# A change to a kernel

A Trainium2 kernel in raw Bass. Each change is traced through the code before it is run; then its result is given, and at the end why.

## The inputs

From the reference program:

~~~python
D_MODEL = 1024
BATCH = 1
SEQ = 256
DEPTH = 2
HEAD_DIM = 64
D_RNN = D_MODEL // 2
H_RNN = D_RNN // HEAD_DIM
RNN_BLOCK = D_RNN // H_RNN
CONV_W = 4
RG_C = 8.0
H_FOX = (D_MODEL // 2) // HEAD_DIM
FOX_W = H_FOX * HEAD_DIM
H_SB = D_MODEL // HEAD_DIM
SB_W = H_SB * HEAD_DIM
D_FF = 11 * D_MODEL // 4
Q_BLOCK = 128
RMS_EPS = 1e-6
N_EVEN = (DEPTH + 1) // 2
N_ODD = DEPTH // 2
HY_IN = 2 * D_RNN + 3 * FOX_W + H_FOX
HY_MIX = D_RNN + FOX_W
GRID_W = 64
CTX_LEN = 256
A_HEADS = 8
A_KV_HEADS = 2
A_WINDOW = 128
A_BLOCK = 128
B_HEADS = 8
NA_ROWS = 8
NA_COLS = 16
QA_W = A_HEADS * HEAD_DIM
KVA_W = A_KV_HEADS * HEAD_DIM
QKVB_W = B_HEADS * HEAD_DIM
EVEN_SPLITS = (QA_W, QA_W + KVA_W, QA_W + 2 * KVA_W, QA_W + 2 * KVA_W + QKVB_W, QA_W + 2 * KVA_W + 2 * QKVB_W)
EVEN_IN = QA_W + 2 * KVA_W + 3 * QKVB_W
EVEN_OUT = (A_HEADS + B_HEADS) * HEAD_DIM
C_HEADS = 16
C_Q_RANK = 384
C_KV_RANK = 256
C_NOPE = 64
C_ROPE = 32
C_V = 64
C_IN = C_Q_RANK + C_KV_RANK + C_ROPE
def setup_inputs(seed=0):
    out = dict(first_inputs(seed))
    for name, value in second_inputs(seed + 1).items():
        if name != "x":
            out[name + "_2"] = value
    return out
def setup_inputs(seed=0):
    import zlib
    import numpy as np
    out = dict(_drawn_inputs(seed))
    spreads = {}
    factors = {'rg_conv_b': 2.921,
     'rg_gate_b': 8.0,
     'fox_qk_norm': 4.707,
     'norm_mix_2': 8.0,
     'a_q_norm_2': 8.0,
     'a_k_norm_2': 8.0,
     'a_sink_2': 8.0,
     'b_q_norm_2': 8.0,
     'b_k_norm_2': 8.0,
     'b_rpb_2': 8.0,
     'o_qa_norm_2': 8.0,
     'o_kva_norm_2': 7.807,
     'o_qn_nope_2': 8.0,
     'o_qn_rope_2': 8.0,
     'o_kn_nope_2': 8.0,
     'o_kn_rope_2': 8.0}
    for name, (base, spread) in spreads.items():
        noise = np.random.default_rng([zlib.crc32(name.encode()), seed]).standard_normal(out[name].shape)
        drawn = base * np.exp(spread * noise) if base else spread * noise
        out[name] = jnp.asarray(drawn.astype(out[name].dtype))
    for name, factor in factors.items():
        out[name] = (out[name] * factor).astype(out[name].dtype)
    return out
~~~

## The kernel

This version passes the check below. Parts that the changes do not touch are left out, as marked.

~~~python
from contextlib import ExitStack
import numpy as np
import concourse.bass as bass
from concourse import mybir
ALU = mybir.AluOpType
ACT = mybir.ActivationFunctionType
F32 = mybir.dt.float32
F32R = mybir.dt.float32r
AX_X = mybir.AxisListType.X
P = 128
D = 1024
DC = D // P
T = 256
TJ = 2 * T
# ... lines 15 to 20 left out
EPS = 1e-6
# ... lines 22 to 45 left out
def build(nc, ap):
    with ExitStack() as ctx:
        def sb(name, shape, dt=F32):
            return ctx.enter_context(nc.sbuf_tensor(name, shape, dt))
        def sem(name):
            return ctx.enter_context(nc.semaphore(name))
        x = sb("x_res", [P, DC, TJ])
        hh = sb("h_hi", [P, DC, TJ], F32R)
        hl = sb("h_lo", [P, DC, TJ], F32R)
        raw = [sb(f"raw{i}", [P, SLOT]) for i in range(2)]
        wh = [sb(f"w_hi{i}", [P, SLOT], F32R) for i in range(2)]
        wl = [sb(f"w_lo{i}", [P, SLOT], F32R) for i in range(2)]
        scr = sb("scratch", [P, 4096])
        small = sb("small", [P, 64])
        vecs = sb("vecs", [P, NV])
        base_c = sb("base_c", [P, 2 * P + 2])
        mods = sb("mods", [P, 96, 2])
        gmod = sb("gmod", [P, 6, DC])
        cond_s = sb("cond_silu", [P, DC, 32])
        ada_part = sb("ada_part", [P, T])
        n_blk = sb("norm_blk", [P, 6 * T])
# ... lines 67 to 72 stand in the diff
        raw_a = nc.alloc_sbuf_tensor_at("raw_ada", [P, SLOT], F32, offset=at - 4 * SLOT)
        ya_hi = nc.alloc_sbuf_tensor_at("y_high", [P, 4, TJ], F32R, offset=at - 4 * SLOT)
        g_both = nc.alloc_sbuf_tensor_at("g_both", [P, 2, 8192], F32R, offset=at)
        gh, gl = g_both[:, 0, :], g_both[:, 1, :]
        arena = nc.alloc_sbuf_tensor_at("arena", [P, 16384], F32, offset=at)
        assert int(nc.sbuf_base) <= at - 4 * SLOT
        psum = ctx.enter_context(nc.psum_tensor("psum", [P, 8, 512], F32))
# ... lines 80 to 94 left out
        cs = Carve(scr)
        s_buf, p_buf, pt_buf = cs(2, 512), cs(3, 512), cs(2, 512)
        row_t = cs(512)
        cs2 = Carve(scr)
        sq_buf, tmp_buf = cs2(2, 512), cs2(4, 256)
        cs5 = Carve(scr)
        ffn_a, ffn_t, ffn_g, ffn_u = cs5(2, 256), cs5(2, 256), cs5(2, 256), cs5(256)
        cs3 = Carve(scr)
        mlp_r, mlp_g = cs3(512), cs3(512)
        cs4 = Carve(scr)
# ... lines 105 to 120 left out
        e_qk, a_v, b_v = ca(13, TJ), ca(4, P), ca(4, 512)
        b_bias = ca(2, 8, T)
        ac0 = ca.n
        w_mask, col_mask = ca(2, T), ca(T)
        ac1 = ca.n
        ya_lo = nc.alloc_sbuf_tensor_at("y_low", [P, 4, TJ], F32R, offset=at + 4 * ca.n)
        assert ca.n + 4 * TJ <= 16384
        cst = Carve(scr)
# ... lines 129 to 135 stand in the diff
        cm = Carve(arena)
        m_q, m_k, m_v = cm(16, T), cm(16, TJ), cm(4, 1024)
        cd = Carve(creg)
        m_sel, m_bsel, cos_m, sin_m, rot_m = cd(16, 32), cd(16, MQ), cd(T), cd(T), cd(MR)
        NCM = cd.n
        cl5 = Carve(arena)
        lat_c, lat_kv = cl5(3, T), cl5(2, TJ)
# ... lines 143 to 167 left out
        gemm_done = sem("gemm_done")
        bank_free = sem("bank_free")
# ... lines 170 to 189 left out
        e_bias_ready, e_roped = sem("e_bias_ready"), sem("e_roped")
        st_scored, st_shifted, st_exp = sem("st_scored"), sem("st_shifted"), sem("st_exp")
        st_prob, st_turned, st_turn_in = sem("st_prob"), sem("st_turned"), sem("st_turn_in")
        st_out, st_y = sem("st_out"), sem("st_y")
        stored = sem("stored")
        def wait(eng, s, v):
            if isinstance(v, int) and v <= 0:
                return
            eng.wait_ge(s, v)
# ... lines 199 to 210 left out
        class Pos:
# ... lines 212 to 214 left out
            def n(self, name, by=0):
                self.k[name] = self.k.get(name, 0) + by
                return self.k[name]
        LAST_PANEL = sum(n for _, n, _ in weight_plan()) - 1
        def stick_order():
            for g in range(4):
                for m in range(3):
                    yield "proj", (g, m)
                    if g and m != 1:
                        yield "pair", 2 * (g - 1) + m // 2
            for pairs, i in (((6,), 0), ((7,), 1), ((8, 9), 2), ((10,), 3)):
                for k in pairs:
                    yield "pair", k
                yield "out", i
        def fox_jobs():
            for h in range(8):
                r = slice(64 * (h % 2), 64 * (h % 2) + 64)
                for t in range(2):
                    yield dict(q=f_qk[r, h // 2, t * P:(t + 1) * P], k=f_qk[r, 4 + h // 2, :], L=T,
                               scale=HD ** -0.5, fox=(h, t), sink=None, bias=None,
                               v=[f_v[:, b, h * HD:(h + 1) * HD] for b in range(2)], y=(4 + h // 2, T), h=h, t=t)
        def even_steps():
            steps = []
            for kind in "ab":
                for c in range(4):
                    group = 8 * (kind == "b") + 2 * c
                    for t in range(2):
                        steps.append(dict(kind=kind, c=c, base=0, L=TJ, jobs=[(m, t, 0) for m in range(2)],
# ... lines 243 to 246 left out
        E_STEPS = even_steps()
        def even_order():
            def unit(n):
                yield "a", n
                yield "b", n
            for n in range(8):
                yield from unit(n)
                if n in (1, 2, 3, 4, 5, 7):
# ... lines 255 to 290 stand in the diff
                yield "out", q
        def latent_jobs():
            for h in range(16):
                for t in range(2):
                    yield dict(q=m_q[0:MQ, h, t * P:(t + 1) * P], k=m_k[0:MQ, h, :], L=TJ, scale=MQ ** -0.5,
                               bias=None, fox=None, sink=None,
                               v=[m_v[:, b, h * HD:(h + 1) * HD] for b in range(4)], y=(h // 2, 0), h=h, t=t)
        block = ctx.enter_context(nc.Block())
        @block.sync
        def _(sp):
            sp.dma_start(vecs[:], ap["vecs"]).then_inc(vecs_loaded, 16)
            p, off = 0, 0
            for name, n, width in weight_plan():
                panels = ap["weights"][off:off + n * P * width].rearrange("(n p w) -> n p w", p=P, w=width)
                def load(j, s, base=p, panels=panels, width=width):
                    wait(sp, lo_ready, 2 * (base + j - 1))
# ... lines 307 to 309 left out
                for j in range(first):
# ... lines 311 to 316 left out
                    else:
                        sp.dma_start(x[:, :, T:TJ], ap["x_ctx"]).then_inc(ctx_loaded, 16)
# ... lines 319 to 326 left out
            wait(sp, bank_free, FINAL_UNITS + 2)
# ... lines 328 to 330 left out
        def _(pool):
            def ada_load(k):
                wait(pool, ada_done, k)
# ... lines 334 to 342 left out
            pool.wait_ge(gemm_done, EV["hy_in"])
            pool.dma_start(arena[:, fc0:fc1], ap["fox_c"]).then_inc(phase_loaded[0], 16)
            ada_loads(12, 34)
            pool.wait_ge(gemm_done, EV["sb_in"])
            pool.dma_start(arena[:, sc0:sc1], ap["sb_c"]).then_inc(phase_loaded[1], 16)
            pool.dma_start(creg[:, 0:NCE], ap["even_c"]).then_inc(phase_loaded[2], 16)
            ada_loads(34, ADA_PANELS)
            pool.wait_ge(gemm_done, EV["e_in"])
            pool.dma_start(arena[:, ac0:ac1], ap["even_m"]).then_inc(phase_loaded[2], 16)
            pool.dma_start(b_bias.rearrange("p a b c -> p (a b c)"), ap["rpb"]).then_inc(bias_loaded, 16)
            pool.wait_ge(phase_loaded[2], 32)
            pool.wait_ge(bias_loaded, 16)
            for t in range(2):
                nc.gpsimd.tensor_tensor(b_bias[:, t, :, :], b_bias[:, t, :, :],
                                        col_mask.unsqueeze(1).broadcast_to([P, 8, T]), ALU.add).then_inc(e_bias_ready, 1)
            pool.wait_ge(st_y, 9)
            pool.dma_start(creg[:, 0:NCM], ap["latent_c"]).then_inc(phase_loaded[3], 16)
        @block.scalar
        def _(act):
            pos = Pos()
            def hi(s, turn, e, w, between=None):
                act.wait_ge(raw_loaded[s], 16 * turn)
                wait(act, gemm_done, e)
                for n, a in enumerate((slice(0, w // 2), slice(w // 2, w))):
                    nc.scalar.activation(wh[s][:, a], raw[s][:, a], ACT.Copy).then_inc(hi_ready, 1)
# ... lines 368 to 373 left out
            def square(c):
                n = pos.n("sqn", 1)
                wait(act, n_acc_done, 8 * ((n - 1) // 8) + c - 1)
# ... lines 377 to 380 left out
            def square_pair(c, u):
                act.wait_ge(bank_free, u + 3)
                square(c)
                square(c + 1)
            def square_root():
                act.wait_ge(n_summed, pos.n("root", 1))
# ... lines 387 to 406 left out
            def swiglu(i, j):
                n = pos.n("unit") + 2 * i + j
                act.wait_ge(scaled_a, n + 1)
                nc.scalar.activation(ffn_t[:, j, :], ffn_a[:, j, :], ACT.Tanh, scale=0.5).then_inc(tanh_done, 1)
                act.wait_ge(bank_free, pos.u + 2 * i + j + 3)
                nc.scalar.activation(flat(gh, (2 * i + j) * T, T), ffn_g[:, j, :], ACT.Copy).then_inc(g_hi_done, 1)
            def ffn(f, lead):
                stage(11, 2, 1, 2, swiglu, peel=1, lead=lead)
                pos.n("unit", 22)
# ... lines 416 to 428 left out
            def softmax_jobs(jobs):
                base = pos.n("jobs")
                for k in range(len(jobs) + 2):
                    if k < len(jobs):
# ... lines 433 to 435 left out
                        wait(act, turn_done, j - 2)
# ... lines 437 to 443 left out
                    if k >= 2:
# ... lines 445 to 447 left out
                        wait(act, pv_done, j - 1)
                        nc.scalar.activation(pt_buf[:, j % 2, 0:L], psum[:, 4 + j % 2, 0:L],
                                             ACT.Copy).then_inc(turn_in, 1)
                pos.n("jobs", len(jobs))
            def stick_pair(k):
# ... lines 453 to 455 left out
                        nc.scalar.activation(sb_e[:, h % 2, :], sb_e[:, h % 2, :], ACT.Exp, scale=-1.0).then_inc(sb_e_done, 1)
                    for h in (2 * k, 2 * k + 1):
                        act.wait_ge(sb_e_done, 4 * k + 1 + h % 2)
                        nc.scalar.activation(sb_e[:, h % 2, :], sb_e[:, h % 2, :], ACT.Ln, bias=1.0).then_inc(sb_e_done, 1)
                if 1 <= k <= 8:
                    wait(act, sb_o_done, k - 2)
                    for h in (2 * k - 2, 2 * k - 1):
                        act.wait_ge(sb_i_in, h + 1)
                        nc.scalar.activation(sb_w[:, h % 4, :], sb_z[:, h % 4, :], ACT.Exp).then_inc(sb_w_done, 1)
            def step_slot(k):
                if 1 <= k <= len(E_STEPS):
                    act.wait_ge(st_turned, k)
                    wait(act, st_out, k - 2)
                    for m in range(2):
                        nc.scalar.activation(st_pt[:, 2 * ((k - 1) % 2) + m, :], psum[:, 4 + m, :],
                                             ACT.Copy).then_inc(st_turn_in, 1)
                if k < len(E_STEPS):
                    s, z = E_STEPS[k], 8 + 4 * (k % 2)
                    nj = len(s["jobs"])
                    act.wait_ge(st_shifted, k + 1)
                    if s["kind"] == "a":
                        nc.scalar.activation(st_small[:, 32 + z:32 + z + nj], st_small[:, 24 + z:24 + z + nj], ACT.Exp)
                    for n, (m, t, col) in enumerate(s["jobs"]):
                        nc.scalar.activation(st_p[:, 2 * (k % 2) + m, col:col + s["L"]], psum[:, 2 + m, col:col + s["L"]],
                                             ACT.Exp, bias=st_small[:, z + n:z + n + 1],
                                             accum_out=st_small[:, 8 + z + n:9 + z + n]).then_inc(st_exp, 1)
            def even():
                sums = 0
                unit_of = {}
                for what, k in even_order():
                    if what == "a":
                        if k % 2 == 0:
                            hi_next(0, 0, 1, pos.e, SLOT)
                            pos.p += 1
                        unit_of[k] = pos.u
                        pos.u += 1
                        pos.e += 1
                    elif what == "sum":
                        act.wait_ge(bank_free, unit_of[k + (k >= 5)] + 3)
                        wait(act, e_sq_used, sums - 1)
                        nc.scalar.activation(e_sq[:, sums % 2, :], e_qk[:, k, :], ACT.Square).then_inc(e_sq_made, 1)
                        sums += 1
                    elif what == "root":
# ... lines 499 to 502 left out
                    elif what in ("spread", "rope"):
                        pos.u += 1
                        pos.e += 1
                    elif what == "slot":
                        step_slot(k)
                    elif what == "out":
# ... lines 509 to 520 left out
            for f in range(4):
# ... lines 522 to 546 left out
                elif f == 2:
                    for what, k in stick_order():
# ... lines 549 to 552 left out
                        elif what == "out":
# ... lines 554 to 558 left out
            norm(TJ)
            even()
            norm(TJ)
# ... lines 562 to 564 left out
            norm(TJ)
# ... lines 566 to 568 left out
            norm(TJ)
# ... lines 570 to 576 left out
            for h in range(1, 16):
                nc.scalar.activation(m_k[64:96, h, :], m_k[64:96, 0, :], ACT.Copy).then_inc(krope_done, 1)
# ... lines 579 to 584 left out
        def _(dve):
# ... lines 586 to 623 left out
            def freed(u):
                dve.wait_ge(bank_free, u + 3)
            def swiglu_evac():
# ... lines 627 to 631 left out
                def evac(i, j):
# ... lines 633 to 638 left out
                    dve.wait_ge(gemm_done, pos.e + 2 * i + j + 1)
# ... lines 640 to 649 left out
                    V.tensor_tensor(ffn_g[:, j, :], ffn_u[:], psum[:, bank, T:2 * T], ALU.mult).then_inc(bank_free, 1)
# ... lines 651 to 683 left out
            def inverse_norm():
                dve.wait_ge(n_rooted, pos.n("root", 1))
                V.reciprocal(n_inv, n_root).then_inc(n_inv_done, 1)
                dve.wait_ge(n_inv_done, pos.n("root"))
# ... lines 688 to 691 left out
            def ffn_out(f, gain):
                for q in range(16):
# ... lines 694 to 696 left out
                    if q % 2:
                        c = q // 2
                        dve.wait_ge(gemm_done, pos.e + q + 1)
                        V.scalar_tensor_tensor(n_add, psum[:, (pos.u + c) % 2, 0:T], 0.25, n_inv, ALU.mult,
                                               ALU.mult).then_inc(bank_free, 1)
# ... lines 702 to 716 left out
            def pair_out(k, u, gain):
                xs = x[:, 2 * k:2 * k + 2, 0:T]
                V.tensor_tensor(xs, psum[:, u % 2, :].rearrange("p (a b) -> p a b", a=2), xs, ALU.add).then_inc(bank_free, 1)
# ... lines 720 to 730 left out
            def squares(parts):
                for src in parts:
                    q = pos.n("sq")
                    wait(dve, sq_used, q - 1)
# ... lines 735 to 744 left out
            def root(rows, n, factor, eps=EPS):
# ... lines 746 to 781 left out
            def softmax_jobs(jobs):
                base = pos.n("jobs")
                for k in range(len(jobs) + 4):
                    if k < len(jobs):
# ... lines 786 to 789 left out
                        wait(dve, exp_done, j - 1)
                        if job["fox"]:
                            h, t = job["fox"]
                            kk = do(V.scalar_tensor_tensor(sb_, f_mask[:, t, :], ci[:, t, h:h + 1], cj[:, h, :],
# ... lines 794 to 835 left out
            def evac_copies(copies, e, by=None):
                dve.wait_ge(gemm_done, e)
                for n, (dst, src) in enumerate(copies):
                    ins = V.tensor_copy(dst, src) if by is None else V.tensor_tensor(dst, src, by, ALU.mult)
                    if n == len(copies) - 1:
                        ins.then_inc(bank_free, 1)
# ... lines 842 to 851 left out
            V.memset(small[:, 60:61], 0.0).then_inc(bank_free, 1)
            V.memset(small[:, 61:62], 0.0).then_inc(bank_free, 1)
# ... lines 854 to 877 left out
            def hybrid():
# ... lines 879 to 961 left out
                for k in range(4):
                    lo_next(k, 0, 1)
                    dve.wait_ge(gemm_done, pos.e + k + 1)
# ... lines 965 to 968 left out
            def stick_pair(k):
                if k < 8:
                    wait(dve, sb_w_done, 2 * k - 2)
# ... lines 972 to 987 left out
                if k >= 3:
# ... lines 989 to 992 left out
                    V.tensor_tensor(hl[:, c, T:TJ], o, hh[:, c, T:TJ].bitcast(F32), ALU.subtract).then_inc(sb_y, 1)
            def stick():
                halves = lambda b: psum[:, b, :].rearrange("p (a b) -> p a b", a=2)
                def out_slice(i):
                    lo_next(0, 0, 1)
                    pos.p += 1
                    for m in range(4):
                        dve.wait_ge(gemm_done, pos.e + m + 1)
# ... lines 1001 to 1019 left out
            def derive(layer, which, name, who, slot):
                c0 = 48 * layer + 8 * (1 + 3 * which)
                g = vecs[:, VOFF[name] + 8 * layer:VOFF[name] + 8 * layer + 8]
                step(V.scalar_tensor_tensor(gmod[:, slot, :], mods[:, c0:c0 + 8, who], 1.0, g, ALU.add, ALU.mult))
# ... lines 1024 to 1030 left out
            def gated_unit(c, bank, e, u, layer, what, joint):
                dve.wait_ge(gemm_done, e)
# ... lines 1033 to 1039 left out
                ins.then_inc(bank_free, 1)
                freed(u)
            def step_shift(k):
                s, z = E_STEPS[k], 4 * (k % 2)
# ... lines 1044 to 1046 left out
                src = psum[:, 2:4, 0:TJ]
# ... lines 1048 to 1061 left out
            def step_weigh(k):
                s, z = E_STEPS[k], 4 * (k % 2)
                nj = len(s["jobs"])
                tot, rec, es = (st_small[:, o + z:o + z + nj] for o in (16, 24, 40))
                dve.wait_ge(st_exp, sum(len(v["jobs"]) for v in E_STEPS[0:k + 1]))
                if s["kind"] == "a":
                    step(V.tensor_tensor(tot, tot, es, ALU.add))
                step(V.reciprocal(rec, tot))
                for n, (m, t, col) in enumerate(s["jobs"]):
                    p = st_p[:, 2 * (k % 2) + m, col:col + s["L"]]
                    ins = V.tensor_scalar(p, p, rec[:, n:n + 1], None, ALU.mult)
                ins.then_inc(st_prob, 1)
            def step_read(k):
                s = E_STEPS[k]
                if s["last"]:
                    g = s["group"]
                    o = psum[:, 6 + (g % 2 if g >= 8 else 0), 0:T]
                    cols = slice(s["base"], s["base"] + T)
                    y_hi, y_lo = ((ya_hi, ya_lo) if g < 8 else (hh, hl))
                    dve.wait_ge(st_out, k + 1)
                    step(V.tensor_copy(y_hi[:, s["c"], cols], o))
                    V.tensor_tensor(y_lo[:, s["c"], cols], o, y_hi[:, s["c"], cols].bitcast(F32),
                                    ALU.subtract).then_inc(st_y, 1)
            def even():
# ... lines 1086 to 1090 left out
                def place(n):
                    b = n % 2
                    if n <= 4:
                        return lambda s: (e_qk[:, n, :], psum[:, s, :])
                    if n == 5:
                        return lambda s: (a_v[:, :, :], psum[:, s, :].rearrange("p (a b) -> p a b", a=4))
                    if n <= 13:
                        return lambda s: (e_qk[:, n - 1, :], psum[:, s, :])
# ... lines 1099 to 1101 left out
                for what, k in even_order():
# ... lines 1103 to 1106 left out
                    elif what == "b":
                        evac_copies([place(k)(pos.u % 2)], pos.e + 1)
                    elif what == "root":
                        rows = (10, 16)[k]
                        dve.wait_ge(e_rooted, k + 1)
                        V.reciprocal(e_row[0:rows, :], e_row[0:rows, :]).then_inc(e_row_done, 1)
                    elif what == "spread":
                        dve.wait_ge(gemm_done, pos.e + 1)
                        V.scalar_tensor_tensor(e_qk[:, k, :], e_qk[:, k, :], gains[k], psum[:, pos.u % 2, :], ALU.mult,
                                               ALU.mult).then_inc(bank_free, 1)
                        freed(pos.u)
                        pos.u += 1
# ... lines 1119 to 1138 stand in the diff
                            pos.p += 1
                        gated_unit(k % 8, pos.u % 2, pos.e + 1, pos.u, 0, 2, True)
                        pos.u += 1
                        pos.e += 1
            def relu2(bank, e, u, dst, fs, gn):
                dve.wait_ge(gemm_done, e)
                V.tensor_scalar(mlp_r[:], psum[:, bank, :], 0.0, None, ALU.max).then_inc(bank_free, 1)
# ... lines 1146 to 1166 left out
            def mlp_latent():
# ... lines 1168 to 1174 left out
                def evac_out(i, j):
                    if j % 2:
                        k = 2 * i + j // 2
                        bank = (pos.u + j // 2) % 2
                        dve.wait_ge(gemm_done, pos.e + 4 * i + j + 1)
# ... lines 1180 to 1183 left out
                        wide_seq(V.scalar_tensor_tensor(xs, psum[:, bank, T:TJ], g, xs, ALU.mult, ALU.add), k)
                        V.scalar_tensor_tensor(xs, psum[:, bank, 0:T], g, xs, ALU.mult, ALU.add).then_inc(bank_free, 1)
                        freed(pos.u + k)
                stage(4, 4, 1, 2, evac_out, last=True)
            def latent():
# ... lines 1189 to 1207 left out
                head_norms([m_k[0:MQ, 0, :]] + [m_k[0:HD, h, :] for h in range(1, 16)], 32, TJ,
# ... lines 1209 to 1226 left out
                def evac(i, j):
                    u = pos.u + 2 * i + j
                    dve.wait_ge(gemm_done, pos.e + 2 * i + j + 1)
# ... lines 1230 to 1238 left out
                    ins.then_inc(bank_free, 1)
# ... lines 1240 to 1249 left out
            dve.wait_ge(bank_free, pos.u + 2)
# ... lines 1251 to 1261 left out
        def _(pe):
# ... lines 1263 to 1266 left out
            def product(out, pairs):
                for n, (sh, sl, mh, ml) in enumerate(pairs):
                    mm(out, sh, mh, start=n == 0, stop=False)
                    mm(out, sh, ml, start=False, stop=False)
                    ins = mm(out, sl, mh, start=False, stop=n == len(pairs) - 1)
                return ins
# ... lines 1273 to 1276 left out
            def bank(u):
                pe.wait_ge(bank_free, u + 1)
# ... lines 1279 to 1286 left out
            def wtile(s, k, c, width):
                a = k * width + c * P
                return wh[s][:, a:a + P], wl[s][:, a:a + P]
# ... lines 1290 to 1295 left out
            def first_chunks(out, s):
                for m in range(2):
                    for k in range(DC):
                        if m == 0:
                            pe.wait_ge(h_ready, pos.n("h", 1))
                        w_hi, w_lo = wtile(s, k, m, 2 * P)
# ... lines 1302 to 1315 left out
            def ffn(f):
                ab = pos.n("ada", 11) - 11
                def into(i, j, s):
                    bank(pos.u + 2 * i + j)
                    chunks = first_chunks if isinstance(i, int) and i == 0 and j == 0 else two_chunks
                    chunks(psum[:, (pos.u + j) % 2, :], s).then_inc(gemm_done, 1)
# ... lines 1322 to 1330 left out
                def out_of(i, j, s):
                    half = j % 2
# ... lines 1333 to 1343 left out
                    ins.then_inc(gemm_done, 1)
# ... lines 1345 to 1350 left out
            def ada(k):
                pe.wait_ge(ada_loaded, 16 * k + 16)
                wait(pe, ada_copied, k)
# ... lines 1354 to 1358 left out
            def ada_sum(k):
                pe.wait_ge(ada_copied, k + 1)
                wait(pe, ada_in, k)
# ... lines 1362 to 1365 left out
            def sums(tables, n, rows, last_rows=None):
                u = pos.n("su", 1)
                wait(pe, small_free, u - 6)
# ... lines 1369 to 1376 left out
            def small_out():
                u = pos.n("su", 1)
                wait(pe, small_free, u - 6)
# ... lines 1380 to 1389 left out
            def softmax_jobs(jobs):
                base = pos.n("jobs")
                for k in range(len(jobs) + 3):
                    if k < len(jobs):
                        j, job = base + k, jobs[k]
                        wait(pe, exp_done, j - 1)
                        mm(psum[:, 2 + j % 2, 0:job["L"]], job["q"], job["k"], start=True,
                           stop=True).then_inc(score_done, 1)
                    if 2 <= k <= len(jobs) + 1:
                        j, job = base + k - 2, jobs[k - 2]
                        pe.wait_ge(prob_ready, j + 1)
                        wait(pe, turn_in, j - 1)
# ... lines 1402 to 1405 left out
                    if k >= 3:
                        j, job = base + k - 3, jobs[k - 3]
                        pe.wait_ge(turn_in, j + 1)
                        if j % 4 == 0:
                            wait(pe, y_ready, j // 4 - 1)
# ... lines 1411 to 1418 left out
            def unit():
                bank(pos.u)
                b = pos.u % 2
                pos.u += 1
                pos.e += 1
                return psum[:, b, :]
# ... lines 1425 to 1428 left out
            def chunk_unit(s, m, width, n, kc=DC, src=(hh, hl), k0=0, col=None):
                a0 = m * P if col is None else col
                out = unit()
                product(out[:, 0:n], [(wh[s][:, k * width + a0:k * width + a0 + P],
                                       wl[s][:, k * width + a0:k * width + a0 + P],
                                       hh[:, k0 + k, 0:n], hl[:, k0 + k, 0:n]) for k in range(kc)]).then_inc(gemm_done, 1)
            def token_tiles(s, tiles, col, cols, width):
# ... lines 1436 to 1441 left out
                ins.then_inc(gemm_done, 1)
            def hybrid():
                for k in range(8):
                    s = take()
                    (two_chunks if k else first_chunks)(unit(), s).then_inc(gemm_done, 1)
# ... lines 1447 to 1478 left out
                for k in range(4):
                    s = take()
                    two_chunks(unit(), s, T).then_inc(gemm_done, 1)
            def out_proj():
                def work(i, j, s):
                    bank(pos.u + 2 * i + j)
                    two_chunks(psum[:, (pos.u + j) % 2, :], s).then_inc(gemm_done, 1)
                stage(2, 2, 1, 2, work)
            def stick_pair(k, u0):
                if k < 8:
                    c = k
                    wait(pe, sb_z_in, 2 * k)
                    if k % 2 == 0:
                        pe.wait_ge(bank_free, u0 + 3 * (k // 2 + 1) + 2)
# ... lines 1493 to 1499 left out
                if 1 <= k <= 8:
                    wait(pe, sb_i_in, 2 * k - 2)
# ... lines 1502 to 1509 left out
                if 2 <= k <= 9:
                    c = k - 2
                    pe.wait_ge(sb_w_done, 2 * c + 2)
                    wait(pe, sb_y, c - 1)
# ... lines 1514 to 1522 left out
            def stick():
                u0 = pos.u
                for what, k in stick_order():
                    if what == "proj":
                        s = take()
                        if k[1] < 2:
                            (two_chunks if k != (0, 0) else first_chunks)(unit(), s).then_inc(gemm_done, 1)
# ... lines 1530 to 1535 left out
                    elif what == "out":
                        s = take()
                        pe.wait_ge(sb_y, 2 * k + 2)
                        for m in range(4):
# ... lines 1540 to 1544 left out
                            ins.then_inc(gemm_done, 1)
                    else:
                        stick_pair(k, u0)
            def joint_chunks(i, j, s, per_iter):
                for m in range(2):
                    bank(pos.u + 2 * per_iter * i + 2 * j + m)
                    product(psum[:, (pos.u + m) % 2, :],
                            [(*wtile(s, k, m, 2 * P), hh[:, k, :], hl[:, k, :]) for k in range(DC)]
                            ).then_inc(gemm_done, 1)
            def step_scores(k):
                s = E_STEPS[k]
                c, L, base = s["c"], s["L"], s["base"]
                wait(pe, st_exp, sum(len(v["jobs"]) for v in E_STEPS[0:k]))
                q, key = (c, 4) if s["kind"] == "a" else (5 + c, 9 + c)
                for t in sorted({job[1] for job in s["jobs"]}):
                    for m in range(2):
                        r = slice(64 * m, 64 * m + 64)
                        col = 0 if base == 0 else t * T
                        ins = mm(psum[:, 2 + m, col:col + L], e_qk[r, q, base + t * P:base + (t + 1) * P],
                                 e_qk[r, key, TJ - L:TJ], start=True, stop=base != 0)
# ... lines 1565 to 1569 left out
            def step_turn(k):
                s = E_STEPS[k]
                pe.wait_ge(st_prob, k + 1)
                wait(pe, st_turn_in, 2 * k)
# ... lines 1574 to 1577 left out
                ins.then_inc(st_turned, 1)
            def step_out(k):
                s = E_STEPS[k]
                g, c = s["group"], s["c"]
                pe.wait_ge(st_turn_in, 2 * k + 2)
                if s["first"]:
                    wait(pe, st_y, g if g <= 8 else g - 1)
                bank_ = 6 + (g % 2 if g >= 8 else 0)
                tiles = range(4) if s["base"] == 0 else range(2, 4)
                for t in sorted({job[1] for job in s["jobs"]}):
                    for n, tile in enumerate(tiles):
                        for m in range(2):
# ... lines 1590 to 1592 left out
                            ins = mm(psum[64 * m:64 * m + 64, bank_, t * P:(t + 1) * P], v,
                                     st_pt[:, 2 * (k % 2) + m, at_:at_ + P], start=n == 0, stop=n == len(tiles) - 1)
                ins.then_inc(st_out, 1)
            def even():
                pe.wait_ge(h_ready, pos.n("h"))
                rope_after = {}
                for what, k in even_order():
                    if what in "ab":
                        if what == "a":
                            if k % 2 == 0:
                                s = take()
                            out = unit()
                        h = int(what == "b")
                        if k == 5:
                            for t in ((0, 1), (2, 3))[h]:
                                ins = product(out[:, t * P:(t + 1) * P],
                                              [(hh[:, kk, t * P:(t + 1) * P], hl[:, kk, t * P:(t + 1) * P],
                                                *wtile(s, kk, 1, 2 * P)) for kk in range(DC)])
                        elif k < 14:
                            for kk in range(4 * h, 4 * h + 4):
                                w_hi, w_lo = wtile(s, kk, k % 2, 2 * P)
                                mm(out, w_hi, hh[:, kk, :], start=kk == 0, stop=False)
                                mm(out, w_hi, hl[:, kk, :], start=False, stop=False)
                                ins = mm(out, w_lo, hh[:, kk, :], start=False, stop=kk == DC - 1)
                        else:
                            t = 2 * (k % 2) + h
                            ins = product(out[:, h * T:h * T + T],
                                          [(hh[:, kk, t * P:(t + 1) * P], hl[:, kk, t * P:(t + 1) * P],
                                            wh[s][:, kk * T:kk * T + T], wl[s][:, kk * T:kk * T + T])
                                           for kk in range(DC)])
                        if h:
                            ins.then_inc(gemm_done, 1)
                    elif what == "sum":
# ... lines 1626 to 1633 left out
                    elif what == "spread":
                        rows = 10 if k < 5 else 16
                        pe.wait_ge(e_row_done, 1 + (k >= 5))
                        rope_after[k] = pos.u + 3
                        mm(unit(), e_bsel[0:rows, k, :], e_row[0:rows, :], start=True, stop=True).then_inc(gemm_done, 1)
                    elif what == "rope":
                        pe.wait_ge(bank_free, rope_after[k])
                        out = unit()
                        mm(out[:, 0:T], rot_a[:], e_qk[:, k, 0:T], start=True, stop=True).then_inc(gemm_done, 1)
                    elif what == "slot":
                        if k in (0, 3, 6, 9):
# ... lines 1645 to 1651 stand in the diff
                            step_scores(k)
                        if 1 <= k <= len(E_STEPS):
                            step_turn(k - 1)
                        if 2 <= k <= len(E_STEPS) + 1:
                            step_out(k - 2)
# ... lines 1657 to 1667 stand in the diff
                def out_of(i, j, s):
                    bank(pos.u + 2 * i + j)
                    product(psum[:, (pos.u + j) % 2, :],
                            [(wh[s][:, k * P:(k + 1) * P], wl[s][:, k * P:(k + 1) * P],
                              gh[:, k * TJ:(k + 1) * TJ], gl[:, k * TJ:(k + 1) * TJ]) for k in range(16)]
                            ).then_inc(gemm_done, 1)
                stage(4, 2, 1, 2, out_of)
            def mlp_latent():
                pe.wait_ge(h_ready, pos.n("h"))
                def into(i, j, s):
                    bank(pos.u + 2 * i + j)
                    two_chunks(psum[:, (pos.u + j) % 2, :], s).then_inc(gemm_done, 1)
                stage(8, 2, 1, 2, into)
                pe.wait_ge(g_ready, pos.n("g", 16))
                def out_of(i, j, s):
                    half = j % 2
                    if half == 0:
                        bank(pos.u + 2 * i + j // 2)
                    out = psum[:, (pos.u + j // 2) % 2, :]
                    for k in range(16):
                        a, g0 = k * P, (half * 16 + k) * T
                        first, last = half == 0 and k == 0, half == 1 and k == 15
                        mm(out, wh[s][:, a:a + P], g_both[:, :, g0:g0 + T], start=first, stop=False)
                        ins = mm(out[:, 0:T], wl[s][:, a:a + P], gh[:, g0:g0 + T], start=False, stop=last)
                    ins.then_inc(gemm_done, 1)
                stage(4, 4, 1, 2, out_of)
            def latent():
# ... lines 1695 to 1700 left out
                chunk_unit(s, 1, 2 * P, TJ)
                s = take()
                chunk_unit(s, 0, 160, TJ)
                chunk_unit(s, 0, 160, TJ, col=32)
                norm(T, 3)
                norm(TJ, 2, 2)
                pe.wait_ge(h_ready, pos.n("h"))
                for n in (3, 3, 2):
                    s, width = take(), 2 * n * MQ
                    for m in range(n):
                        out = unit()
                        for r in range(2):
                            a = (2 * m + r) * MQ
                            ins = product(out[0:MQ, r * T:(r + 1) * T],
# ... lines 1715 to 1717 left out
                        ins.then_inc(gemm_done, 1)
                for k in range(2):
                    s = take()
                    for m in range(8):
                        chunk_unit(s, m, D, TJ, kc=2, k0=3)
                    wv = [w[s][:].rearrange("p (k h d) -> p k h d", k=2, d=P) for w in (wh, wl)]
                    for t in range(4):
                        out = unit()
                        product(out[:, :], [(hh[:, 3 + kk, t * P:(t + 1) * P], hl[:, 3 + kk, t * P:(t + 1) * P],
                                             wv[0][:, kk, :, HD:P], wv[1][:, kk, :, HD:P]) for kk in range(2)]
                                ).then_inc(gemm_done, 1)
                pe.wait_ge(phase_loaded[3], 16)
                head_norms([(MQ, T)] * 16, 32, T, lambda c: m_sel[0:MQ, c, :], lambda c, m: m_bsel[0:32, c, 0:m])
                head_norms([(MQ, TJ)] + [(HD, TJ)] * 15, 32, TJ, lambda c: m_sel[0:HD if c else MQ, c, :],
# ... lines 1732 to 1747 left out
            norm(TJ, halves=2)
            even()
            norm(TJ, halves=2)
# ... lines 1751 to 1753 left out
            norm(TJ, halves=2)
# ... lines 1755 to 1760 left out
for _name, _n, _w in weight_plan():
    EV[_name] = _e
    _e += _n * _EVENTS.get(_name, 0)
# ... lines 1764 to 1777 left out
        ins = []
# ... lines 1779 to 1802 left out
    for half in range(2):
# ... lines 1804 to 1872 left out
        for half in range(2):
# ... lines 1874 to 1938 left out
~~~

## The check

Each version is built for the chip and then run in the instruction-level simulator with its race detector on. The run must end, and the outputs must be finite and agree with the reference within bounds. A version can fail by a data race, a semaphore race, a deadlock, NaN or inf, wrong values, a read of memory that it has not written, or a refusal by the build. The simulator fills memory that was never written with NaN and refuses most reads of bytes that still belong to an earlier tile.

## Change 1, to the kernel above

~~~diff
--- before.py
+++ after.py
@@ -67,6 +67,7 @@
         n_sq = n_blk[:, 0:TJ].rearrange("p (a b) -> p a b", a=2)
         n_acc, n_root, n_inv, n_add = (n_blk[:, k * T:(k + 1) * T] for k in range(2, 6))
         st_small = sb("step_small", [P, 64])
+        e_tmp = sb("rope_tmp", [P, T])
         creg = sb("const_region", [P, 2720])
         ARENA = 4 * 16384
         at = int(nc.sbuf_usable_end) // 64 * 64 - ARENA - 64
@@ -129,7 +130,6 @@
         st_p, st_pt = cst(4, TJ), cst(4, TJ)
         e_sq = n_blk[:, 0:2 * TJ].rearrange("p (a b) -> p a b", a=2)
         e_row = n_blk[:, 2 * TJ:3 * TJ]
-        e_tmp = scr[:, 0:2 * T].rearrange("p (a b) -> p a b", a=2)
         cc = Carve(creg)
         e_sel, e_bsel, cos_a, sin_a, rot_a = cc(13, 32), cc(13, P), cc(T), cc(T), cc(P)
         NCE = cc.n
@@ -255,36 +255,42 @@
                     yield "sum", n - 1 if n < 6 else n - 2
                 if n == 5:
                     yield "root", 0
-            for c in range(5):
-                yield "spread", c
+            yield "spread", 4
+            yield "spread", 0
             yield from unit(8)
+            yield "rope", 4
             yield "sum", 6
-            yield "rope", 4
             yield "rope", 0
+            yield "spread", 1
+            smalls = {(9, "b"): (("rope", 1), ("spread", 2)), (10, "b"): (("spread", 3), ("rope", 2)),
+                      (11, "b"): (("rope", 3),)}
             k = 0
             for n in range(9, 15):
                 for half in "ab":
-                    yield "slot", k
                     yield half, n
-                    k += 1
                     if half == "a":
                         yield "sum", n - 2
-                        if n == 14:
-                            yield "root", 1
-                    elif n < 12:
-                        yield "rope", n - 8
-            for n in (15, 16):
-                yield from unit(n)
-                for c in range(4):
-                    yield "spread", 5 + 4 * (n - 15) + c
-            yield "slot", k
+                    yield from smalls.get((n, half), ())
+                    yield "slot", k
+                    k += 1
+            yield "root", 1
+            yield from unit(15)
+            yield from unit(16)
+            yield "spread", 5
+            yield "spread", 9
+            yield "slot", 12
             yield "a", 17
-            yield "slot", k + 1
+            yield "slot", 13
             yield "b", 17
+            yield "spread", 6
+            yield "spread", 10
+            later = {14: 7, 15: 11, 17: 8, 18: 12}
             q = 0
-            for k in range(k + 2, len(E_STEPS) + 3):
+            for k in range(14, len(E_STEPS) + 3):
                 yield "slot", k
-                if k not in (18, 21, 24, 25, 26):
+                if k in later:
+                    yield "spread", later[k]
+                if k in (15, 16, 18, 19, 21, 22, 23, 24):
                     yield "out", q
                     q += 1
             for q in range(8, 16):
@@ -1119,20 +1125,19 @@
                         pos.e += 1
                     elif what == "rope":
                         dve.wait_ge(gemm_done, pos.e + 1)
-                        V.tensor_tensor(e_tmp[:, k % 2, :], psum[:, pos.u % 2, 0:T], sin_a[:], ALU.mult).then_inc(bank_free, 1)
+                        V.tensor_tensor(e_tmp[:], psum[:, pos.u % 2, 0:T], sin_a[:], ALU.mult).then_inc(bank_free, 1)
                         freed(pos.u)
                         step(V.tensor_tensor(e_qk[:, k, 0:T], e_qk[:, k, 0:T], cos_a[:], ALU.mult))
-                        V.tensor_tensor(e_qk[:, k, 0:T], e_qk[:, k, 0:T], e_tmp[:, k % 2, :], ALU.add).then_inc(e_roped, 1)
+                        V.tensor_tensor(e_qk[:, k, 0:T], e_qk[:, k, 0:T], e_tmp[:], ALU.add).then_inc(e_roped, 1)
                         dve.wait_ge(e_roped, (k + 1) % 5 + 1)
                         pos.u += 1
                         pos.e += 1
                     elif what == "slot":
-                        if 1 <= k <= len(E_STEPS):
-                            step_weigh(k - 1)
+                        if k >= 3:
+                            step_read(k - 3)
                         if k < len(E_STEPS):
                             step_shift(k)
-                        if k >= 3:
-                            step_read(k - 3)
+                            step_weigh(k)
                     elif what == "out":
                         if k % 4 == 0:
                             lo_next(0, 0, 1)
@@ -1645,7 +1650,9 @@
                             pe.wait_ge(e_roped, k // 3 + 2)
                         if k == 12:
                             pe.wait_ge(e_bias_ready, 2)
-                            pe.wait_ge(bank_free, pos.u + 2)
+                        if k in (12, 15, 18, 21):
+                            c = (k - 12) // 3
+                            pe.wait_ge(bank_free, max(rope_after[5 + c], rope_after[9 + c]))
                         if k == 14:
                             pe.wait_ge(bank_free, pos.u + 2)
                         if k < len(E_STEPS):
@@ -1657,11 +1664,18 @@
                     elif what == "out":
                         if k % 4 == 0:
                             s = take()
-                        if k in (0, 8):
-                            pe.wait_ge(st_y, 8 + k)
+                        if k == 0:
+                            pe.wait_ge(st_y, 8)
                         y_hi, y_lo = (ya_hi, ya_lo) if k < 8 else (hh, hl)
-                        product(unit(), [(*wtile(s, kk, k % 4, TJ), y_hi[:, kk, :], y_lo[:, kk, :])
-                                         for kk in range(4)]).then_inc(gemm_done, 1)
+                        out = unit()
+                        for kk in range(4):
+                            if k == 8:
+                                pe.wait_ge(st_y, 8 + 2 * kk + 2)
+                            w_hi, w_lo = wtile(s, kk, k % 4, TJ)
+                            mm(out, w_hi, y_hi[:, kk, :], start=kk == 0, stop=False)
+                            mm(out, w_hi, y_lo[:, kk, :], start=False, stop=False)
+                            ins = mm(out, w_lo, y_hi[:, kk, :], start=False, stop=kk == 3)
+                        ins.then_inc(gemm_done, 1)
             def mlp_joint():
                 stage(4, 2, 2, 4, lambda i, j, s: joint_chunks(i, j, s, 2))
                 pe.wait_ge(g_ready, pos.n("g", 16))
~~~

### Trace

1. The diff, hunk by hunk.
 - Hunk 1 adds `e_tmp = sb("rope_tmp", [P, T])`, 1 KiB per partition.
 - Hunk 2 removes the old `e_tmp`, two halves of `scr[:, 0:2 * T]`.
 - Hunk 3 reorders `even_order`: spreads, ropes, `root 1`, slots and outs move. This touches PSUM banks 0/1, `e_qk`, `e_row` and `e_bsel`.
 - Hunk 4 (DVE) makes rope use one `e_tmp`; a slot is now read(k-3), shift(k), weigh(k).
 - Hunk 5 (PE) replaces the slot 12 wait with `rope_after` waits at 12, 15, 18 and 21.
 - Hunk 6 (PE) opens the out product into a loop with `st_y` waits per kk for k == 8.

2. Hunks 1 and 2: does the new buffer fit, and is it written before it is read? It adds 256*4 = 1024 bytes. The full total cannot be formed, since SLOT and NV are unprinted; `assert int(nc.sbuf_base) <= at - 4 * SLOT` guards it. The first rope op writes `e_tmp`, `freed(pos.u)` waits for that write's `bank_free`, and the add then reads it. Reuse: the next rope's write comes after `dve.wait_ge(e_roped, (k + 1) % 5 + 1)`, so the add has completed. Rope order is 4, 0, 1, 2, 3, which gives waits 1, 2, 3, 4, 5. One buffer is enough.

3. Hunk 3, unit numbering. PE takes a unit number at "a", while DVE evacuates at "b". Would a spread or rope between the halves swap banks? `smalls` has only "b" keys, and between a and b stand only "sum" and "slot". For n = 17 only slot 13 lies between. Numbers stay aligned on PE, ACT and DVE.

4. Slot needs for kind a. The sequence is a9, sum 7, slot 0; b9, rope 1, spread 2, slot 1; a10, sum 8, slot 2; b10, spread 3, rope 2, slot 3; a11, sum 9, slot 4; b11, rope 3, slot 5; then two slots per n, up to slot 11 after b14. `pe.wait_ge(e_roped, k // 3 + 2)` asks for 2, 3, 4, 5 at slots 0, 3, 6, 9. Ropes finished in the list by then: 2, 3, 5, 5. Each rope k follows its spread k, and PE waits `rope_after[k]`. No wait looks forward.

5. `e_row`: can `root 1` overwrite rows that spread 3 still reads? On PE, spread 3 precedes sum 12 (after a14), and the root needs that sum's result. Matmuls complete in program order by the Trainium skill's TensorE page, so a signal from sum 12 covers spread 3. The ACT root lines are left out; the order itself is right.

6. Hunk 4, the slot handshake, as a possible deadlock. At slot k PE runs scores(k) (exp of k-1), turn(k-1) (`st_prob` >= k, now from DVE slot k-1) and out(k-2) (`st_turn_in` >= 2k-2, from ACT slot k-1). ACT slot k waits `st_turned` k, then `st_shifted` k+1. DVE slot k reads k-3 (`st_out` from PE slot k-1), shifts k, then weighs k after ACT's exp of k. Trips: slot 0 is scores, shift, exp, weigh. Slot 13 has the full shape above, with turn(12), out(11) and read(10) as well. Past the last step only the turn, out and read remain. Every edge goes to an earlier slot or follows one direction inside the slot, so there is no cycle. `st_y` at PE's first step of a group g <= 8 needs read(k-3), which DVE now issues first in slot k.

7. Hunk 5: are q and key of kind b ready? Slot 12 follows spreads 5 and 9; slot 15 follows 6 and 10 (after b17); slot 18 follows 7 (after slot 14) and 11 (after 15); slot 21 follows 8 (after 17) and 12 (after 18). `rope_after[k] = pos.u + 3` is the freed count of that spread's unit. The keys exist and the waits are met. At slot 14 the kept wait `bank_free >= pos.u + 2` covers `b_v`.

8. Late spreads read constants: `mm(unit(), e_bsel[0:rows, k, :], e_row[0:rows, :], ...)`. Who else writes `e_bsel`? It is carved from `creg`: `e_sel` takes 13*32 = 416, so `e_bsel` covers 416 to 2080, with index 8 at 1440..1568 and index 12 at 1952..2080. The Pool queue ends with `pool.wait_ge(st_y, 9)` and `pool.dma_start(creg[:, 0:NCM], ap["latent_c"])`. With MQ = 64 + 32 = 96, `m_sel` and `m_bsel` alone take 16*32 + 16*96 = 2048, and `cos_m`, `sin_m` add 512, so NCM is above 2560. The DMA covers both entries, on all partitions.

9. When does `st_y` reach 9? The a kind has eight groups, and group 8 is the first b group. The a steps take three slots per c (the `k // 3` wait), with b from slot 12. The printed line gives t = 0 and t = 1 to one group; the step's `first`/`last` flags are in left-out lines, but `st_y` must count one per group, as the waits on g show. So group 8 ends at step 13, and DVE reads it in slot 16 (16-3 = 13). After that `st_y` is 9.

10. Which spreads remain then? Spread 11 stands after slot 15: DVE waits for its `gemm_done` before entering slot 16, so it is ordered before the DMA. Spread 8 stands after slot 17 and spread 12 after slot 18. On PE, slot 17 runs step_out(15), the first of group 10, with `wait(pe, st_y, 9)`. So spread 8 issues after the same count that releases the DMA, and spread 12 later still. No printed Pool wait mentions these spreads, and PE waits for `phase_loaded[3]` only in `latent`. In the old order spreads 5 to 12 all preceded slot 12, so `st_y` 9 covered them; the reorder removed that cover and left the Pool wait unchanged. The DMA write of `e_bsel[.., 8]` and `[.., 12]` is unordered with PE's reads of them. It can also give wrong head norms for b heads, since latent constants may already be in place.

11. Hunk 6, remaining. For k == 8, waits are 10, 12, 14, 16 before kk = 0..3, matching two groups per c; k = 9..15 follow on PE. For k = 0, `st_y` 8 suffices for y_a; the first out stands after slot 15, and the eighth group is read at slot 14. The start/stop flags equal those of `product`. Nothing fails here.

12. Weighing: handshakes, unit numbers and `e_tmp` hold. The overwrite of `creg` by the latent load against spreads 8 and 12 is unordered on every schedule, since both sides are released by `st_y` 9. The race detector should report it before any output is compared; wrong values would only come after. The forecast is a data race on `creg`.

Verdict before the run: it fails with a data race (chance of passing: 4 in 100).

### Result

The version failed with a data race.

~~~text
RaceCondition: Single-core race (core 0)
READ(const_region) without proper synchronization with prior op WRITE(const_region) that updates phase_loaded3 to 16, but this READ only waited on phase_loaded3 >= 0. The prior op is SDMA packets on SWDGE queue 0 (qPoolDynamic) engines 0,1,2,3,4,5,6,7,8,9,10,11,12,13,14,15 (#53 on engine 0).
Prior Instruction I-895 :  PL DMACopy wait:S[st_y]>=9 out=[dt.float32@const_region_set:[[2720, 128], [1, 2592]]] in=[dt.float32@in_latent_c_set:[[2592, 128], [1, 2592]]] queue=qPoolDynamic mode=Copy oob_is_err=True cce_op=AluOpType.bypass single_packet=False ant_dge_precooked=False  update:S[phase_loaded3]+=16
Current Instruction I-13255 :  PE Matmult wait:S[bank_free]>=199 out=[dt.float32@psum_set:[[4096, 128], [1, 512]]] in=[dt.float32@norm_blk_set+1024:[[1536, 16], [1, 512]], dt.float32@const_region_set+1440:[[2720, 16], [1, 128]]] start_tensor_calc=True stop_tensor_calc=True tile_size=(32, 128) tile_position=(0, 0)  update:S[gemm_done]++1
~~~

## Trying a fix

Step 10 found this fault. Instruction I-895 is the latent load released by `st_y` 9; I-13255 is the `e_bsel` read at `const_region` float 1440, index 8, so spread 8. The load must wait for a count reached after spread 12; only the Pool wait needs changing.

~~~diff
--- before.py
+++ after.py
@@ -362,5 +362,5 @@
                 nc.gpsimd.tensor_tensor(b_bias[:, t, :, :], b_bias[:, t, :, :],
                                         col_mask.unsqueeze(1).broadcast_to([P, 8, T]), ALU.add).then_inc(e_bias_ready, 1)
-            pool.wait_ge(st_y, 9)
+            pool.wait_ge(st_y, 12)
             pool.dma_start(creg[:, 0:NCM], ap["latent_c"]).then_inc(phase_loaded[3], 16)
         @block.scalar
~~~

Two groups per c make count 12 the end of steps 15 to 17, read by DVE in slot 20. DVE has by then waited for `gemm_done` of spreads 8 and 12, so both reads precede the load. The count is reached without the latent constants, and PE waits for them only in `latent`, so no deadlock follows. The remaining risk is a second fault of the reorder in left-out lines, which the early race could hide. Chance of passing: 82 in 100.

The patched version passed the check.

The pass confirms that `pool.wait_ge(st_y, 12)` cures the race with the whole change kept; the patched version was not run on a chip. It gives up some overlap of the latent load with the later slots. That count 12 closes at step 17 was a guess at left-out lines 243 to 246, where the groups are numbered; on that reading count 11, in slot 19, already follows spread 12.

## Why change 1 failed

The rule comes from the code and the message: a load that overwrites constants must wait until their last reader has finished, and a semaphore count covers only the reads ordered before its increment.

In the kernel before the change, spreads 5 to 12 all stood before slot 12, and DVE evacuated them before its ninth `st_y`.

A chip would be harmed (not run): spread 8 could use latent constants.

The trace in hindsight. The forecast was right, and by the true cause. Steps 8 to 10 decided it, and they hold.

Step 4 is false in "Ropes finished in the list by then: 2, 3, 5, 5": rope 2 precedes slot 3, so the counts are 2, 4, 5, 5, against 2, 3, 4, 5 required. Its verdict stands.

Step 9 took the group ends partly from left-out lines, and the ACT root lines in step 5 were left out too. Spread 12 was a second exposed reader, which the message does not name; the patched version's wait for 12 covers it.

To carry over. When reads of a constant region are moved later in a schedule, find the load that overwrites that region and check that its semaphore count still comes after the last moved read.
